# A change to a kernel

A Trainium2 kernel in raw Bass. Each change is traced through the code before it is run; then its result is given, and at the end why.

## The inputs

From the reference program:

~~~python
D_MODEL = 1024
BATCH = 1
SEQ = 256
DEPTH = 2
HEAD_DIM = 64
MOBA_HEADS = (D_MODEL // 2) // HEAD_DIM
MOBA_WIDTH = MOBA_HEADS * HEAD_DIM
DIFF_HEADS = (D_MODEL // 2) // (2 * HEAD_DIM)
DIFF_V_DIM = 2 * HEAD_DIM
DIFF_WIDTH = DIFF_HEADS * DIFF_V_DIM
MIX_WIDTH = MOBA_WIDTH + DIFF_WIDTH
IN_WIDTH = 3 * MOBA_WIDTH + 3 * DIFF_WIDTH
MOBA_BLOCK = 256
MOBA_TOPK = 3
MOBA_Q_CHUNK = 64
DENSE_Q_BLOCK = 128
ROPE_THETA = 500000.0
ROPE_DIM = HEAD_DIM // 4
D_FF = -(-(8 * D_MODEL) // (3 * 256)) * 256
N_MOD = 6
EPS = 1e-6
N_MEM = 256
D_MIX = D_MODEL
SB_HEADS = 8
SB_HEAD_DIM = (D_MIX // 2) // SB_HEADS
SB_WIDTH = SB_HEADS * SB_HEAD_DIM
SB_BLOCK = 128
RET_HEADS = 4
RET_HEAD_DIM = (D_MIX // 2) // RET_HEADS
RET_WIDTH = RET_HEADS * RET_HEAD_DIM
RET_CHUNK = 128
ROPE_BASE = 10000.0
IN_COLS = 3 * SB_WIDTH + 4 * RET_WIDTH
XA_HEADS = 4
XA_HEAD_DIM = D_MODEL // XA_HEADS
PEER_HEADS = 8
PEER_NKEYS = 128
PEER_N_EXPERTS = PEER_NKEYS * PEER_NKEYS
PEER_DQ = 256
def setup_inputs(seed=0):
    out = dict(first_inputs(seed))
    for name, value in second_inputs(seed + 1).items():
        if name != "x":
            out[name + "_2"] = value
    return out
def setup_inputs(seed=0):
    import zlib
    import numpy as np
    out = dict(_drawn_inputs(seed))
    spreads = {}
    factors = {'norm_mix': 3.203,
     'moba_q_norm': 5.181,
     'moba_k_norm': 5.237,
     'moba_out_norm': 3.075,
     'diff_q_norm': 4.977,
     'diff_k_norm': 4.772,
     'diff_subln': 3.96,
     'norm_ffn': 3.014,
     'mix_norm_2': 3.706,
     'sb_norm_2': 4.706,
     'ret_norm_2': 6.039,
     'xa_norm_2': 8.0,
     'mem_norm_2': 8.0,
     'peer_norm_2': 10.475,
     'final_norm_2': 31.993}
    for name, (base, spread) in spreads.items():
        noise = np.random.default_rng([zlib.crc32(name.encode()), seed]).standard_normal(out[name].shape)
        drawn = base * np.exp(spread * noise) if base else spread * noise
        out[name] = __import__('jax').numpy.asarray(drawn.astype(out[name].dtype))
    for name, factor in factors.items():
        out[name] = (out[name] * factor).astype(out[name].dtype)
    return out
~~~

## The kernel

This version passes the check below. Parts that the changes do not touch are left out, as marked.

~~~python
import math
from contextlib import ExitStack
import numpy as np
import concourse.bass as bass
from concourse import mybir
P = 128
F32 = mybir.dt.float32
F32R = mybir.dt.float32r
U32 = mybir.dt.uint32
BF16 = mybir.dt.bfloat16
F16 = mybir.dt.float16
I32 = mybir.dt.int32
# ... lines 13 to 20 left out
UN = 2048
# ... lines 22 to 52 left out
class Waits:
    def __init__(self, e):
        self.e, self.past = e, {}
    def wait_ge(self, sem, value):
        if self.past.get(sem, 0) < value:
            self.past[sem] = value
            self.e.wait_ge(sem, value)
class Banks:
# ... lines 61 to 64 left out
    def take(self, key, b):
        if b is None:
            b = 4 + self.turn % 4
            self.turn += 1
        before = self.held.get(b)
# ... lines 70 to 72 left out
    def pair(self, key):
# ... lines 74 to 76 left out
        before = [self.held.get(b), self.held.get(b + 1)]
# ... lines 78 to 128 left out
def program(nc, a, out):
# ... lines 130 to 142 left out
    HT = Halves(at("ht", 57344, 2 * UN, F32R)[:, :])
# ... lines 144 to 156 left out
    def psum(key):
        return bank[banks.where.get(key, 0)]
    def parts(key):
        b = banks.where.get(key, 0)
# ... lines 161 to 238 left out
    ends = {("mix1", l): first["wout", l] + 3 for l in range(DEPTH)}
    ends.update({("ffn", l): first["ffn", l] + 32 for l in range(DEPTH)})
    ends.update({("mix2", l): first["wout2", l] + 3 for l in range(DEPTH)})
    ends.update({("x", l): first["wo", l] + 3 for l in range(DEPTH)})
    ends.update({("peer", l): first["pv", l] + 63 for l in range(DEPTH)})
    chain = [("mix1", 0), ("ffn", 0), ("mix1", 1), ("ffn", 1)] + [(x, l) for l in range(DEPTH) for x in ("mix2", "x", "peer")]
    before = {x: ends[y] for x, y in zip(chain[1:] + ["end"], chain)}
# ... lines 246 to 270 left out
    def fence(on, stage):
        on.wait_ge(*lo.at(min(before[stage] + 1, total - 1)))
        if stage == ("mix2", 0):
            on.wait_ge(*d_kvout[1].at(1))
    def normed(on, name, c):
        if name[0] in ("mix1", "ffn"):
            on.wait_ge(*part_lo.at((*name, c // 2)))
        else:
            on.wait_ge(*took_v.at((*name, c // 2) if c % 2 else (*name, c // 2, "even")))
# ... lines 280 to 283 left out
    def added(on, stage, i):
        if stage[0] in ("mix1", "ffn"):
            on.wait_ge(*(p_add if i < 2 else normal).at((*stage, "x", i)))
        else:
            on.wait_ge(*took_v.at(("y", *stage, i)))
    def y_done(on, stage, i):
        on.wait_ge(*unit.at(ends[stage] if i == 3 else ("y", *stage, i)))
# ... lines 291 to 294 left out
    def region(on, l, u):
        if u < 12:
            for t in range(2):
                on.wait_ge(*d_spill[t].at(l))
            normed(on, ("pn", l), 7)
# ... lines 300 to 306 left out
    def tensor(e, on):
# ... lines 308 to 342 left out
        def gate_row(l, g, bs=(None, None), part=(0, 1)):
            on.wait_ge(*mac.at((l, 1 + g, 7)))
            for q in part:
                b = clear(("mg", l, g, q), bs[q])
                e.matmul(bank[b][:, :], ONES, MACC[l, 1 + g][:, g * 1024 + q * 512:g * 1024 + (q + 1) * 512], start=True,
                         stop=True).then_inc(*modsum.mark((l, "gate", g, q)))
# ... lines 349 to 353 left out
        def wide_unit(key, M, ready, between=None, head=False):
# ... lines 355 to 358 left out
            for n, q in ((n, q) for q in range(8) for n in range(2)) if head else ((n, q) for n in range(2) for q in range(8)):
# ... lines 360 to 365 left out
                if (n, q) == (0, 7) and between is not None:
                    between()
# ... lines 368 to 375 left out
        def a_unit(key, M, ready, between=None, b=None, head=False):
            k = take()
            b = clear(key, b)
            h, w = whi(k).rearrange("p (k n) -> p k n", k=8), wlo(k).rearrange("p (k n) -> p k n", k=8)
            o = [bank[b][:, n * 256:(n + 1) * 256] for n in range(2)]
            c = [slice(n * 128, (n + 1) * 128) for n in range(2)]
            for n, q in ((n, q) for q in range(8) for n in range(2)) if head else ((n, q) for n in range(2) for q in range(8)):
                if n == 0:
                    ready(q)
                e.matmul(o[n], h[:, q, c[n]], M.hi[:, q], start=n == 0 and q == 0, stop=False,
                         skip_group_check=True)
                m = e.matmul(o[n], h[:, q, c[n]], M.lo[:, q], start=False, stop=False,
                             skip_group_check=True)
                if (n, q) == (0, 7) and between is not None:
                    between()
            m.then_inc(*hi_read.mark(k))
            on.wait_ge(*lo.at(k))
            for n in range(2):
                for q in range(8):
                    m = e.matmul(o[n], w[:, q, c[n]], M.hi[:, q], start=False, stop=q == 7,
                                 skip_group_check=True)
            m.then_inc(*unit.mark(k))
            return k
        def b_unit(keys, M, half, ready, b=(None, None), between=None):
            k = take()
            if half == 0:
                for t in range(2):
                    clear(keys[t], b[t])
            h, w = whi(k).rearrange("p (k n) -> p k n", k=4), wlo(k).rearrange("p (k n) -> p k n", k=4)
            for pair in range(2):
                ready(4 * half + 2 * pair + 1)
                for t in range(2):
                    for q in (2 * pair, 2 * pair + 1):
                        o = slice(t * 128, (t + 1) * 128)
                        e.matmul(psum(keys[t])[:, :], M.hi[:, half * 4 + q, o], h[:, q, :], start=half == 0 and q == 0,
                                 stop=False, skip_group_check=True)
                        m = e.matmul(psum(keys[t])[:, :], M.lo[:, half * 4 + q, o], h[:, q, :], start=False, stop=False,
                                     skip_group_check=True)
            m.then_inc(*hi_read.mark(k))
            if between is not None:
                between()
            on.wait_ge(*lo.at(k))
            for t in range(2):
                for q in range(4):
                    o = slice(t * 128, (t + 1) * 128)
                    m = e.matmul(psum(keys[t])[:, :], M.hi[:, half * 4 + q, o], w[:, q, :], start=False,
                                 stop=half == 1 and q == 3, skip_group_check=True)
            m.then_inc(*unit.mark(k))
        def c_unit(stage, M, o, opens, closes, ready, between=None):
            k = take()
            h, w = whi(k).rearrange("p (k n) -> p k n", k=2), wlo(k).rearrange("p (k n) -> p k n", k=2)
            ready()
            def high(i):
                if opens:
                    clear(("y", *stage, i), i)
                for q in range(2):
                    x = slice(i // 2 * 128, i // 2 * 128 + 128)
                    c = slice(i % 2 * 512, (i % 2 + 1) * 512)
                    e.matmul(bank[i][:, :], M.hi[:, o + q, x], h[:, q, c], start=opens and q == 0, stop=False,
                             skip_group_check=True)
                    m = e.matmul(bank[i][:, :], M.lo[:, o + q, x], h[:, q, c], start=False, stop=False,
                                 skip_group_check=True)
                if i == 3:
                    m.then_inc(*hi_read.mark(k))
            def low(i):
                for q in range(2):
                    x = slice(i // 2 * 128, i // 2 * 128 + 128)
                    m = e.matmul(bank[i][:, :], M.hi[:, o + q, x], w[:, q, i % 2 * 512:(i % 2 + 1) * 512], start=False,
                                 stop=closes and q == 1, skip_group_check=True)
                if i == 3:
                    m.then_inc(*unit.mark(k))
                elif closes:
                    m.then_inc(*unit.mark(("y", *stage, i)))
            if closes:
                on.wait_ge(*lo.at(k))
                for i in range(4):
                    if i == 3 and between is not None:
                        between()
                    high(i)
                    low(i)
# ... lines 456 to 461 stand in the diff
        def turn(name, q, src, dg, b=None):
            b = clear((*name, q), b)
            for k in range(2):
                for t in range(2):
                    o = bank[b][:, k * 256 + t * 128:k * 256 + t * 128 + 128]
                    x = src[:, t * 1024 + (2 * q + k) * 128:t * 1024 + (2 * q + k + 1) * 128]
                    if dg is None:
                        m = e.transpose(o, x, IDN)
                    else:
                        m = e.matmul(o, x, dg[:, t * 128:(t + 1) * 128], start=True, stop=True)
            m.then_inc(*turned.mark((*name, q)))
        def turn_rows(name, t):
            for q in range(4):
                if t == 0:
                    clear((*name, q))
                added(on, prior[name], 2 * t + q // 2)
                for k in range(2):
                    c = 2 * q + k
                    m = e.transpose(psum((*name, q))[:, k * 256 + t * 128:k * 256 + t * 128 + 128],
                                    XA[:, t * 1024 + c * 128:t * 1024 + (c + 1) * 128], IDN)
                if t:
                    m.then_inc(*turned.mark((*name, q)))
        def turn_all(name, src, dg):
            on.wait_ge(*normal.at((*name, "diag")))
            for q in range(4):
                turn(name, q, src, dg)
        def first_mixer(l):
            name = ("mix1", l)
            if l == 0:
                warm(name, 7)
                turn_all(("m", 0), MEM, DG[1])
                for i in range(3):
                    if i == 2:
                        turn_all(name, XA, DG[0])
                    a_unit(("K", 0, i), MT, lambda q: normed(on, ("m", 0), q), b=i - 1 if i == 2 else None)
                modulation(0)
                a_unit(("K", 0, 3), MT, lambda q: normed(on, ("m", 0), q), b=2)
            else:
                gate_row(1, 0, (0, 1))
                warm(name, 6)
                turn_all(name, XA, DG[0])
            def turn_query(n):
                for t in range(2):
                    b = clear(("qt", l, n, t), (n * 2 + t) % 4)
                    on.wait_ge(*roped_v.at((l, n, "rope")))
                    for c in range(4):
                        m = e.transpose(bank[b][:, c * 128:(c + 1) * 128],
                                        ag(PRQ + n * 1024 + t * 512 + c * 128, 128), IDN)
                    m.then_inc(*turned.mark(("qt", l, n, t)))
            for nb in range(6):
                keys = [("q", l, nb, t) for t in range(2)]
                b_unit(keys, HT, 0, lambda q: normed(on, name, q))
                if l and nb == 2:
                    for t in range(2):
                        on.wait_ge(*d_mem[t].at(l))
                    for q in range(4):
                        turn(("m", l), q, MEM, DG[1], q)
                if nb >= 3:
                    turn_query(nb - 3)
                b_unit(keys, HT, 1, lambda q: normed(on, name, q))
            turn_query(3)
            def scores(nq, hs):
                last = l == 0 and nq and hs[0] == 6
                of = [bank[clear(("s", l, nq, h), 4 + h % 2 if last else None)] for h in hs]
                on.wait_ge(*took_a.at(("qt", l, nq, 1)))
                on.wait_ge(*took_a.at(("qt", l, nq + 1, 1)))
                on.wait_ge(*v_set.at("masks"))
                def rows(n, h, first, count):
                    return AG[64 * (h % 2):64 * (h % 2) + 64, QKT + n * 1024 + h // 2 * 256 + first:][:, 0:count]
                for o, h in zip(of, hs):
                    e.matmul(o[:, 0:128], rows(nq, h, 0, 128), rows(nq + 1, h, 0, 128), start=True, stop=False,
                             skip_group_check=True)
                for o, h in zip(of, hs):
                    e.matmul(o[:, 128:384], rows(nq, h, 128, 128), rows(nq + 1, h, 0, 256), start=False, stop=False,
                             skip_group_check=True)
                for o, h in zip(of, hs):
                    e.matmul(o[:, :].rearrange("p (a n) -> p a n", a=2)[:, :, 0:128], IDNB[:, :],
                             MASKB[:, :].unsqueeze(1).broadcast_to([P, 2, 128]), start=False, stop=True,
                             skip_group_check=True).then_inc(*scored.mark(("s", l, nq, h)))
            def turn_weights(i):
                b = clear(("pt", l, i), {9: 0, 10: 1, 11: 4}.get(i) if l == 0 else None)
                if i < 8:
                    on.wait_ge(*took_a.at(("s", l, 0, i)))
                else:
                    on.wait_ge(*v_soft.at(("w", l, i)))
                p = ag(PR + (i % 4) * 384, 384)
                for j in range(3):
                    m = e.transpose(bank[b][:, j * 128:(j + 1) * 128], p[:, j * 128:(j + 1) * 128], IDN)
                m.then_inc(*turned.mark(("pt", l, i)))
            def values(i):
                o, c, d, of = (0, i * 64, 64, 0) if i < 8 else (2 if l else 6, (i - 8) * 128, 128, 1)
                if i in (0, 8):
                    for t in range(2):
                        clear(("o", l, i // 4 + t), o + t)
                on.wait_ge(*took_a.at(("pt", l, i)))
                on.wait_ge(*took_a.at(("q", l, 4 + of, 1)))
                pt = ag(PTR + (i % 4) * 384, 384)
                v = [ag(PRV + of * 1024 + t * 512 + c, d) for t in range(2)]
                e.matmul(bank[o][:, c:c + d], pt[:, 0:128], v[0], start=True, stop=True)
                e.matmul(bank[o + 1][:, c:c + d], pt[:, 128:256], v[0], start=True, stop=False)
                e.matmul(bank[o + 1][:, c:c + d], pt[:, 256:384], v[1], start=False, stop=True).then_inc(
                    *valued.mark(("o", l, i)))
            def step(i):
                if i < 8:
                    if i % 2 == 0:
                        scores(0, (i, i + 1))
                elif i < 12:
                    scores(2, (2 * (i - 8), 2 * (i - 8) + 1))
                if l == 0 and i == 13:
                    for q in range(2):
                        out_part(("o1", l), OO, q, 5 - 5 * q)
                if 2 <= i < 14:
                    turn_weights(i - 2)
                if 3 <= i < 15:
                    values(i - 3)
                if l and i >= 14:
                    out_part(("o1", l), OO, i - 14)
            def fill(f):
                if f < 4:
                    def ready(q):
                        normed(on, ("m", l), q)
                        if q % 4 == 3:
                            step(f * n)
                    b_unit([("V", l, f // 2, t) for t in range(2)], MT, f % 2, ready, b=(2, 3),
                           between=None if l else lambda: step(f * n + 1))
                else:
                    a_unit(("K", l, f - 4), MT, lambda q: normed(on, ("m", l), q), lambda: step(f * n),
                           (2, 3, 0, 1)[f - 4])
                if (f + 1) * n < 12 or l:
                    step((f + 1) * n - 1)
            n = 2 if l else 3
            for f in range(8 if l else 4):
                fill(f)
            for i in range(16 if l else 11, 16):
                step(i)
            project(("o1", l), ("mix1", l), OO)
        def out_part(name, o, q, b=None):
# ... lines 599 to 613 stand in the diff
            warm(name, 6)
            turn_all(name, XA, DG[0])
            def down(i):
                c_unit(name, HID, (i % 2) * 2, i == 0, i == 10, lambda: on.wait_ge(*part_lo.at(("hid", l, i))))
            for i in range(11):
                wide_unit(("g", l, i), HT, lambda q: normed(on, name, q), head=i == 0)
                wide_unit(("u", l, i), HT, lambda q: normed(on, name, q))
                if l == 0 and i in (8, 9):
                    b = banks.where["g", 0, i]
                    column_turns(1, 0, (2 * i - 16, 2 * i - 15), (b, b + 1))
                if i:
                    down(i - 1)
            down(10)
        def second_mixer(l):
            name = ("mix2", l)
            if l == 0:
                turn_rows(name, 0)
            turn_rows(name, 1)
            def ready(q):
                normed(on, name, q)
            def rows():
                b = clear(("rows", l), 0)
                on.wait_ge(*normal.at((*name, "diag")))
                e.matmul(bank[b][:, 0:256], ONES, DG[0], start=True, stop=True).then_inc(*turned.mark(("rows", l)))
            def logits(c):
                for h in (2 * c, 2 * c + 1):
                    clear(("sb", l, h), 2 + h % 2)
                on.wait_ge(*took_v.at(("f", l, 2 * (c // 2) + 1)))
                for i in range(3):
                    for h in (2 * c, 2 * c + 1):
                        p0 = 64 * (h % 2)
                        q = AG[p0:p0 + 64, SBQ + c * 256 + (i > 0) * 128:][:, 0:128]
                        k = AG[p0:p0 + 64, SBK + c * 256 + (i > 1) * 128:][:, 0:128]
                        m = e.matmul(bank[2 + h % 2][:, i * 128:(i + 1) * 128], k, q, start=i == 0, stop=True,
                                     skip_group_check=True)
                        if i == 2:
                            m.then_inc(*scored.mark(("sb", l, h)))
            def sticks(h):
                b = 2 + h % 2
                s = ag(RING + (h % 4) * 768 + 384, 384)
                tneg, oneg = ag(TN, 128), ag(TN + 128, 128)
                on.wait_ge(*p_keep.at(("soft", l, h)))
                on.wait_ge(*d_k2.at(l))
                for i in range(3):
                    o = slice(i * 128, (i + 1) * 128)
                    m = e.matmul(bank[b][:, o], tneg, s[:, o], start=False, stop=i != 1, skip_group_check=True)
                    if i == 1:
                        m = e.matmul(bank[b][:, o], oneg, s[:, 256:384], start=False, stop=True, skip_group_check=True)
                m.then_inc(*scored.mark(("stick", l, h)))
            def stick_values(h):
                if h == 0:
                    clear(("ov", l, 0), 0)
                    clear(("ov", l, 1), 1)
                on.wait_ge(*p_keep.at(("exp", l, h)))
                on.wait_ge(*took_a.at(("sv", l, 1)))
                w = ag(RING + (h % 4) * 768, 384)
                o = slice(h * 64, h * 64 + 64)
                v = [ag(SBV + t * 512 + h * 64, 64) for t in range(2)]
                e.matmul(bank[0][:, o], w[:, 0:128], v[0], start=True, stop=True)
                e.matmul(bank[1][:, o], w[:, 128:256], v[0], start=True, stop=False)
                e.matmul(bank[1][:, o], w[:, 256:384], v[1], start=False, stop=True).then_inc(*valued.mark(("sb", l, h)))
            def retention_scores(c):
                of = [bank[clear(("ret", l, 2 * c + j))] for j in range(2)]
                on.wait_ge(*p_mul.at(("r", l, 3)))
                q, k = ([[AG[64 * j:64 * j + 64, x + c * 512 + i * 256:][:, 0:256] for i in range(2)] for j in range(2)]
                        for x in (RQ, RK))
                for i in range(2):
                    for j in range(2):
                        e.matmul(of[j][:, 0:256], k[j][i][:, 0:128], q[j][i], start=i == 0, stop=i == 1,
                                 skip_group_check=True)
                for i in range(2):
                    for j in range(2):
                        m = e.matmul(of[j][:, 256:384], k[j][i][:, 128:256], q[j][i][:, 128:256], start=i == 0,
                                     stop=i == 1, skip_group_check=True)
                        if i == 1:
                            m.then_inc(*scored.mark(("ret", l, 2 * c + j)))
            def retention_values(h):
                if h == 0:
                    clear(("ov", l, 2), 2)
                    clear(("ov", l, 3), 3)
                on.wait_ge(*took_v.at(("ret", l, h)))
                on.wait_ge(*took_a.at(("rv", l, 1)))
                w = ag(RT + h * 384, 384)
                v = [ag(RV + t * 512 + h * 128, 128) for t in range(2)]
                o = slice(h * 128, h * 128 + 128)
                e.matmul(bank[2][:, o], w[:, 0:128], v[0], start=True, stop=True)
                e.matmul(bank[3][:, o], w[:, 128:256], v[0], start=True, stop=False)
                e.matmul(bank[3][:, o], w[:, 256:384], v[1], start=False, stop=True).then_inc(*valued.mark(("ret", l, h)))
            for i in range(14):
                if i < 4:
                    a_unit(("f", l, i), HT, ready, head=i == 0)
                    if i == 1:
                        rows()
                elif i < 6:
                    b_unit([("sv", l, t) for t in range(2)], HT, i - 4, ready)
                elif i < 10:
                    a_unit(("r", l, i - 6), HT, ready)
                elif i < 12:
                    b_unit([("rv", l, t) for t in range(2)], HT, i - 10, ready)
                else:
                    b_unit([("rg", l, t) for t in range(2)], HT, i - 12, ready)
                for h in {6: (0, 1), 7: (2, 3), 9: (4, 5), 10: (6, 7)}.get(i, ()):
                    stick_values(h)
                if i in (3, 5, 7, 9):
                    sticks(i - 3)
                    sticks(i - 2)
                if i in (2, 4, 6, 8):
                    logits(i // 2 - 1)
                if i == 11:
                    retention_scores(0)
                if i == 12:
                    retention_values(0)
                    retention_values(1)
                    retention_scores(1)
                if i == 13:
                    retention_values(2)
                    retention_values(3)
            out_part(("o2", l), OO2, 0)
            out_part(("o2", l), OO2, 1)
            project(("o2", l), ("mix2", l), OO2, lambda: turn_rows(("x", l), 0))
        def cross(l):
            name = ("x", l)
            turn_rows(name, 1)
            def memory():
                on.wait_ge(*d_kv.at(l))
            def query(h):
                wide_unit(("xq", l, h), HT, lambda q: normed(on, name, q), head=h == 0)
            def score(h):
                b = clear(("xs", l, h))
                on.wait_ge(*took_v.at(("xq", l, h)))
                memory()
                for t in range(2):
                    for i in range(2):
                        o = (2 * h + i) * 256
                        m = e.matmul(bank[b][:, t * 256:(t + 1) * 256], ag(QTX + o + t * 128, 128), ag(KT + o, 256),
                                     start=i == 0, stop=i == 1, skip_group_check=True)
                m.then_inc(*scored.mark(("xs", l, h)))
            def turn_weights(h):
                b = clear(("xt", l, h))
                on.wait_ge(*v_soft.at(("xw", l, h)))
                p = ag(PB + (h % 3) * 512, 512)
                for i in range(2):
                    for t in range(2):
                        m = e.transpose(bank[b][:, i * 256 + t * 128:i * 256 + t * 128 + 128],
                                        p[:, t * 256 + i * 128:t * 256 + i * 128 + 128], IDN)
                m.then_inc(*turned.mark(("xt", l, h)))
            def values(h):
                b = clear(("xo", l, h))
                on.wait_ge(*took_a.at(("xt", l, h)))
                memory()
                pt = ag(PTB + (h % 2) * 512, 512)
                for i in range(2):
                    for j in range(2):
                        m = e.matmul(bank[b][:, i * 256:(i + 1) * 256], ag(VM + j * 1024 + h * 256 + i * 128, 128),
                                     pt[:, j * 256:(j + 1) * 256], start=j == 0, stop=j == 1, skip_group_check=True)
# ... lines 769 to 775 stand in the diff
            query(2)
            score(1)
            turn_weights(0)
            query(3)
            score(2)
            turn_weights(1)
            values(0)
            score(3)
            turn_weights(2)
            values(1)
            project(0)
            turn_weights(3)
            values(2)
            project(1)
            values(3)
            project(2)
            project(3)
        def peer(l):
            name = ("peer", l)
            turn_rows(name, 1)
            def ready(q):
                normed(on, ("pn", l), q)
            def turn_normed(q):
                on.wait_ge(*took_a.at(("xn", l, 1)))
                turn(("pn", l), q, XN2, None, (q + 1) % 4)
            for i in range(9):
                if i < 8:
                    wide_unit(("pq", l, i), RAWT, lambda q: normed(on, name, q), head=i == 0)
                else:
                    wide_unit(("a", l, 0), HT, ready)
                if i:
                    h = i - 1
                    b = clear(("ps", l, h), h % 4)
                    on.wait_ge(*took_v.at(("pq", l, h)))
                    on.wait_ge(*d_keys.at(l))
                    for t in range(2):
                        for p in range(2):
                            m = e.matmul(bank[b][:, (t * 2 + p) * 128:(t * 2 + p + 1) * 128],
                                         ag(QT + (2 * h + p) * 256 + t * 128, 128), ag(KY + (2 * h + p) * 128, 128),
                                         start=True, stop=True)
                    m.then_inc(*scored.mark(("ps", l, h)))
                for q in {1: (0, 1, 2), 2: (3,)}.get(i, ()):
                    turn_normed(q)
            def gate(half, g):
                w = OH[half][g % len(OH[half])]
                A = w[:, 0:1024].rearrange("p (t i) -> p t i", t=8)
                B = w[:, 1024:2048].rearrange("p (c t j) -> p c t j", t=8, c=2)
                b = clear(("hot", l, half, g), 4 * half + g % 4)
                on.wait_ge(*hot.at((l, half, g)))
                for i in range(8):
                    for c in range(2):
                        m = e.matmul(bank[b][:, i * 64:(i + 1) * 64], A[:, i], B[:, c, i], start=c == 0, stop=c == 1)
                m.then_inc(*gated.mark((l, half, g)))
            plan = Gates()
            for u in range(64):
                if u == GATES:
                    for t in range(2):
                        b = clear(("top", l, t), t)
                        on.wait_ge(*top.at((l, "final")))
                        for i in range(3):
                            m = e.transpose(bank[b][:, i * 128:(i + 1) * 128], ag(II + (t * 3 + i) * 128, 128), IDN)
                        m.then_inc(*turned.mark(("top", l, t)))
                if u == 58:
                    while plan.left():
                        for g in plan.step(2)[0]:
                            gate(0, g)
                due = plan.step(pace(u))[0] if GATES < u < 58 else []
                def between():
                    for g in due:
                        gate(0, g)
                if u:
                    wide_unit(("a", l, u), HT, ready, between)
            plan = Gates()
            for v in range(64):
                if v < 31:
                    for g in plan.step(1 if v else 2)[0]:
                        gate(1, g)
                if v == 31:
                    while plan.left():
# ... lines 855 to 861 stand in the diff
        for l in range(DEPTH):
            second_mixer(l)
            cross(l)
            peer(l)
    def scalar(e, on):
        at, used = [0], [0]
        def upto(k):
            while at[0] <= min(k, total - 1):
                j = at[0]
                at[0] += 1
                u = place_of[j]
                landed(on, u)
                if j >= NSP:
                    on.wait_ge(*hi_read.at(j - NSP))
                    on.wait_ge(*lo.at(j - NSP))
                e.activation(whi(j), slot[u][0], ACT.Copy).then_inc(*hi.mark(j))
        def take():
            k = used[0]
            used[0] += 1
            upto(k + 1)
            return k
        def squares(name, slot_, src, junk, ready, part=range(4)):
            ss = ST[:, 16 * slot_:16 * slot_ + 4]
            for i in part:
                ready(i)
                if i >= 2:
                    on.wait_ge(*squared.at((*name, i - 2)))
                e.activation(junk[:, (i % 2) * 512:(i % 2 + 1) * 512], src[:, i * 512:(i + 1) * 512], ACT.Square,
                             scale=1.0 / 32, accum_out=ss[:, i:i + 1]).then_inc(*squared.mark((*name, i)))
        def turn_scaled(key, scale, M, free):
            on.wait_ge(*turned.at(key))
            free()
            for k in range(2):
                c = 2 * key[-1] + k
                e.activation(M.hi[:, c], psum(key)[:, k * 256:(k + 1) * 256], ACT.Copy,
                             scale=scale[:, c:c + 1]).then_inc(*took_a.mark(key))
        def split(dst, src, key):
            e.activation(dst, pair(src), ACT.Copy).then_inc(*part_hi.mark(key))
        def apart(dst, key, k):
            on.wait_ge(*unit.at(k))
            e.copy(pair(dst), parts(key)[0]).then_inc(*took_a.mark(key))
        def turn_moved(name, l, part, free):
            bias, scale = shifts(l, part)
            for q in range(4):
                if q % 2:
                    ps = psum((*name, q))
                    on.wait_ge(*turned.at((*name, q)))
                    on.wait_ge(*took_v.at(("mc", l, part)))
                    free()
                    for k in range(2):
                        c = 2 * q + k
                        e.activation(TMP[:, c * 256:(c + 1) * 256], ps[:, k * 256:(k + 1) * 256], ACT.Identity,
                                     scale=scale[:, c:c + 1], bias=bias[:, c:c + 1]).then_inc(*took_a.mark((*name, q)))
                    on.wait_ge(*took_a.at((*name, q)))
                else:
                    on.wait_ge(*took_v.at((*name, q)))
                free()
                split(HT.hi[:, 2 * q:2 * q + 2], TMP[:, q * 512:(q + 1) * 512], (*name, q))
        def copy(dst, key, ready):
            ready()
            e.copy(dst, psum(key)[:, :]).then_inc(*took_a.mark(key))
        def head_squares(name, os, sqs, ready):
            for t in range(2):
                ready(t)
                e.activation(sqs[t], os[t], ACT.Square).then_inc(*a_soft.mark((*name, "sq", t)))
        def softmax(key, spans, scales, dst, st):
            on.wait_ge(*v_soft.at((*key, "nb")))
            for i, (c0, c1) in enumerate(spans):
                nb, sm = ST[:, st + 3 * i + 1:st + 3 * i + 2], ST[:, st + 3 * i + 2:st + 3 * i + 3]
                e.activation(dst[:, c0:c1], psum(key)[:, c0:c1], ACT.Exp, bias=nb, scale=scales[i],
                             accum_out=sm).then_inc(*took_a.mark(key))
        def memory_key(k, i):
            key = ("K", 0, i)
            on.wait_ge(*unit.at(k))
            e.copy(ag(OO + i * 512, 512), psum(key)[:, :]).then_inc(*took_a.mark(key))
        def out_parts(name, l, qs):
            g = COLS[:, l * 64 + 16:l * 64 + 24] if name[0] == "o1" else gcols(l, 1)
            for q in qs:
                turn_scaled((*name, q), g, HT, lambda: on.wait_ge(*unit.at(last_h[0])))
        last_h = [0]
        def first_mixer(l):
            name = ("mix1", l)
# ... lines 944 to 965 left out
            for nb in range(6):
# ... lines 967 to 973 left out
                for t in range(2):
                    key = ("q", l, nb, t)
                    on.wait_ge(*unit.at(k))
                    if nb < 4:
                        normed(on, name, 7)
# ... lines 979 to 1083 left out
        def second_mixer(l):
            name = ("mix2", l)
# ... lines 1086 to 1090 left out
            for q in range(4):
                turn_scaled((*name, q), gcols(l, 0), HT, lambda: on.wait_ge(*unit.at(last_h[0])))
# ... lines 1093 to 1157 left out
        def cross(l):
# ... lines 1159 to 1164 left out
            for q in range(4):
                turn_scaled((*name, q), gcols(l, 2), HT, lambda: on.wait_ge(*unit.at(last_h[0])))
# ... lines 1167 to 1210 left out
        def peer(l):
            name = ("peer", l)
# ... lines 1213 to 1229 left out
            for i in range(9):
# ... lines 1231 to 1235 left out
                for q in {2: (0, 1, 2), 3: (3,)}.get(i, ()):
                    turn_scaled(("pn", l, q), gcols(l, 4), HT, lambda: on.wait_ge(*unit.at(last_h[0])))
# ... lines 1238 to 1250 left out
            def split_weights(v):
                if v < 64:
                    on.wait_ge(*took_v.at(("hot", l, v // 32, 31)))
                    on.wait_ge(*unit.at(mm1 if v < 2 else mm1 + v - 1))
                    split(HT.hi[:, (v % 2) * 2:(v % 2) * 2 + 2], ag(v * 512, 512), ("w", l, v))
# ... lines 1256 to 1285 left out
        squares(("mix1", 0), 0, XA, XN[:, 0:1024], lambda i: on.wait_ge(*d_x[i // 2].at(0)))
# ... lines 1287 to 1291 left out
        for l in range(DEPTH):
            second_mixer(l)
            cross(l)
            peer(l)
        squares(("end",), 0, XA, XN2[:, 0:1024], lambda i: (fence(on, "end"), added(on, ("peer", 1), i)))
    def vector(e, on):
# ... lines 1298 to 1344 left out
        def gate_row(l, g):
            on.wait_ge(*d_gate[g].at(l))
            for q in range(2):
                key = ("mg", l, g, q)
                sl = slice(q * 512, (q + 1) * 512)
                on.wait_ge(*modsum.at((l, "gate", g, q)))
                e.tensor_tensor(GATE[g][:, sl], psum(key)[:, :], GATE[g][:, sl], ALU.add).then_inc(*took_v.mark(key))
# ... lines 1352 to 1384 left out
        def turn_moved(name, l, part, free, between=None):
# ... lines 1386 to 1396 left out
            if between is not None:
                between()
            for q in range(4):
                split(HT, 2 * q, TMP[:, q * 512:(q + 1) * 512], (*name, q))
                if q == 0:
                    moved(2)
        def add(stage, gate):
            late = []
            for i in range(4):
                key = ("y", *stage, i)
                xs = ag((i // 2) * 1024 + (i % 2) * 512, 512)
                y_done(on, stage, i)
                if gate is None:
# ... lines 1410 to 1418 left out
                e.tensor_tensor(xs, TMP[:, i * 512:(i + 1) * 512], xs, ALU.add).then_inc(*normal.mark((*stage, "x", i)))
# ... lines 1420 to 1443 left out
        def out_parts(name, l, qs):
            g = COLS[:, l * 64 + 16:l * 64 + 24] if name[0] == "o1" else gcols(l, 1)
            for q in qs:
                rest((*name, q), g, HT)
        def first_mixer(l):
            name = ("mix1", l)
# ... lines 1450 to 1458 left out
            def rope(n):
# ... lines 1460 to 1480 left out
                normed(on, name, 7)
# ... lines 1482 to 1488 left out
            for nb in range(6):
                take()
                if nb == 0:
                    if l:
                        gate_row(1, 0)
# ... lines 1494 to 1588 left out
            if l == 0:
                gate_row(0, 0)
# ... lines 1591 to 1595 left out
        def feed_forward(l):
# ... lines 1597 to 1605 left out
            for i in range(11):
# ... lines 1607 to 1609 left out
                if i == 0:
                    gate_row(l, 1)
# ... lines 1612 to 1627 left out
        def second_mixer(l):
            name = ("mix2", l)
            def since():
                fence(on, name)
            for q in range(4):
                rest((*name, q), gcols(l, 0), HT)
# ... lines 1634 to 1706 left out
        def cross(l):
# ... lines 1708 to 1710 left out
            for q in range(4):
                rest((*name, q), gcols(l, 2), HT)
# ... lines 1713 to 1867 left out
        def one_hot(l, half, g):
# ... lines 1869 to 1876 left out
            if half:
                on.wait_ge(*unit.at(ends["peer", l] - 64))
# ... lines 1879 to 1901 left out
        def peer(l):
            name = ("peer", l)
# ... lines 1904 to 1908 left out
            def some(us):
                us += spent[0]
                while us > 0:
                    cost = next(steps, None)
                    if cost is None:
# ... lines 1914 to 1916 left out
            for i in range(9):
# ... lines 1918 to 1922 left out
                for q in {2: (0, 1, 2), 3: (3,)}.get(i, ()):
                    rest(("pn", l, q), gcols(l, 4), HT)
# ... lines 1925 to 1947 left out
            def split_weights(v):
                if v < 64:
                    split(HT, (v % 2) * 2, ag(v * 512, 512), ("w", l, v))
# ... lines 1951 to 1995 left out
        def rotations():
# ... lines 1997 to 1999 left out
            for c, s, sign in ((0, 0, None), (1, 0, None), (2, 1, -1.0), (3, 1, None)):
                if sign is None:
# ... lines 2002 to 2046 left out
        diag(("mix1", 0), 0, lambda: None)
# ... lines 2048 to 2053 left out
        for l in range(DEPTH):
            second_mixer(l)
            cross(l)
            peer(l)
# ... lines 2058 to 2063 left out
    def gpsimd(e, on):
# ... lines 2065 to 2073 left out
        def add(stage):
            for i in range(2):
                xs = ag(i * 512, 512)
                on.wait_ge(*took_v.at(("y", *stage, i)))
                e.tensor_tensor(xs, TMP[:, i * 512:(i + 1) * 512], xs, ALU.add).then_inc(*p_add.mark((*stage, "x", i)))
        def first_mixer(l):
            if l:
                inverse(("mix1", l), 0)
# ... lines 2082 to 2088 left out
            add(("mix1", l))
# ... lines 2090 to 2092 left out
        def second_mixer(l):
            inverse(("mix2", l), 0)
# ... lines 2095 to 2129 left out
        def peer(l):
            inverse(("peer", l), 0)
# ... lines 2132 to 2140 left out
        inverse(("mix1", 0), 0)
# ... lines 2142 to 2144 left out
        for l in range(DEPTH):
            second_mixer(l)
            inverse(("x", l), 0)
            peer(l)
        inverse(("end",), 0)
    def sync(e, on):
# ... lines 2151 to 2205 left out
        def feed_forward(l):
            if l == 0:
# ... lines 2208 to 2211 left out
                on.wait_ge(*took_v.at(("y", "mix1", 0, 3)))
# ... lines 2213 to 2216 left out
        def second_mixer(l):
            fence(on, ("mix2", l))
# ... lines 2219 to 2227 left out
        def peer(l):
            name = ("peer", l)
# ... lines 2230 to 2267 left out
        for l in range(DEPTH):
# ... lines 2269 to 2271 left out
            peer(l)
# ... lines 2273 to 2373 left out
~~~

## The check

Each version is built for the chip and then run in the instruction-level simulator with its race detector on. The run must end, and the outputs must be finite and agree with the reference within bounds. A version can fail by a data race, a semaphore race, a deadlock, NaN or inf, wrong values, a read of memory that it has not written, or a refusal by the build. The simulator fills memory that was never written with NaN and refuses most reads of bytes that still belong to an earlier tile.

## Change 1, to the kernel above

~~~diff
--- before.py
+++ after.py
@@ -456,6 +456,8 @@
                 return
             for i in range(4):
                 high(i)
+            if between is not None:
+                between()
             on.wait_ge(*lo.at(k))
             for i in range(4):
                 low(i)
@@ -599,15 +601,16 @@
             on.wait_ge(*normal.at((*name, "scaled", q // 2)))
             turn(name, q, ag(o, 2048), None, b)
         def project(name, stage, o, between=None):
+            def turn_rest():
+                for q in (2, 3):
+                    out_part(name, o, q, 4 + q if stage == ("mix1", 0) else None)
             for i in range(4):
-                c_unit(stage, HT, i * 2, i == 0, i == 3, lambda: normed(on, name, 2 * i + 1), between)
+                c_unit(stage, HT, i * 2, i == 0, i == 3, lambda: normed(on, name, 2 * i + 1),
+                       {1: turn_rest, 3: between}.get(i))
+                if i == 1 and stage == ("mix1", 0):
+                    gate_row(0, 0, (4, 5))
                 if i == 2 and stage[0] == "mix1":
                     column_turns(stage[1], 1, range(4), range(4, 8))
-                if i == 1:
-                    if stage == ("mix1", 0):
-                        gate_row(0, 0, (4, 5))
-                    for q in (2, 3):
-                        out_part(name, o, q, 4 + q if stage == ("mix1", 0) else None)
         def feed_forward(l):
             name = ("ffn", l)
             gate_row(l, 1, (0, 1))
@@ -769,7 +772,7 @@
                 m.then_inc(*valued.mark(("xo", l, h)))
             def project(h):
                 c_unit(name, MT, h * 2, h == 0, h == 3, lambda: on.wait_ge(*took_v.at(("xo", l, h))),
-                       lambda: turn_rows(("peer", l), 0))
+                       None if h < 3 else lambda: turn_rows(("peer", l), 0))
             query(0)
             query(1)
             score(0)
@@ -855,7 +858,7 @@
                         for g in plan.step(1)[0]:
                             gate(1, g)
                 c_unit(name, HT, (v % 2) * 2, v == 0, v == 63, lambda: on.wait_ge(*part_lo.at(("w", l, v))),
-                       None if l else lambda: turn_rows(("mix2", 1), 0))
+                       None if l or v < 63 else lambda: turn_rows(("mix2", 1), 0))
         for l in range(DEPTH):
             first_mixer(l)
             feed_forward(l)
~~~

### Trace

1. Hunks in order.
 - c_unit, non-closing path: after the four `high(i)` and before `on.wait_ge(*lo.at(k))`, `between()` is now called if given. It touches the tensor queue only, around banks 0 to 3.
 - project: the new `turn_rest` issues `out_part` for q = 2, 3 (banks 6 and 7 in ("mix1", 0), rotating otherwise). It is handed to c_unit 1, and the caller's `between` goes only to c_unit 3. `gate_row(0, 0, (4, 5))` stays after c_unit 1, and the two old `out_part` calls after it are removed.
 - cross.project: `None if h < 3`.
 - peer: `None if l or v < 63`.

2. Which c_unit calls can now reach the new call? Before, `between` was used only under `if closes`, so callers could pass it to every unit. Now a non-closing unit would run it.
 - cross: h = 0, 1, 2 pass None; h = 3 has `closes` true and passes turn_rows(("peer", l), 0). It runs once.
 - peer: v = 0 to 62 pass None. v = 63 closes and, for l = 0, passes turn_rows(("mix2", 1), 0). It runs once.
 - feed_forward's `down` passes nothing, so the default None holds.
 - project: i = 0 and 2 get None from `.get(i)`, i = 1 gets turn_rest, and i = 3 gets the caller's between. For mix1 that is None; for mix2 it is turn_rows(("x", l), 0), inside the closing branch at bank 3.
 No call is duplicated or lost.

3. Does the closing branch still return before the new lines? The context line `return` stands just above `for i in range(4): high(i)`. For i = 3, `closes` is true, so the function leaves before the second `between()`.

4. Names. `turn_rest` uses `out_part`, `name`, `o` and `stage`, all arguments or siblings in scope. Its own loop variable q is local. The dictionary `{1: turn_rest, 3: between}` is built each trip. The lambda `normed(on, name, 2 * i + 1)` is called inside the same trip, so i is right: 1, 3, 5, 7.

5. Order on the tensor queue for ("mix1", 0).
 - Old: unit 1 highs, lo wait, lows, gate_row in banks 4 and 5, out_part 2 in bank 6, out_part 3 in bank 7.
 - New: unit 1 highs, out_part 2, out_part 3, lo wait, lows, gate_row.
 Each `out_part` needs `normal.at((*name, "scaled", 1))` and a `clear` of its bank. Unit 2 still starts with normed(name, 5), which needs q = 2, issued earlier now. Unit 3 needs q = 3.

6. Do the banks collide? Banks 6 and 7 last held ("o", 0, 2) and ("o", 0, 3) from `values` with o = 6. The intervening explicit uses are out_part 0 in bank 5, out_part 1 in bank 0, c_unit 0's clears of banks 0 to 3, and pt 10, 11 in banks 1, 4. None takes 6 or 7. The clear for the two turns therefore still names the same previous holders. The open group of unit 1 sits in banks 0 to 3, so the turns cannot clear its has_written bits: the Trainium skill's PSUM page limits that clearing to the bank written, on the written quadrants. The partial sums survive until the lows, which have start=False.

7. gate_row in banks 4 and 5: its holders are pt 11 (bank 4) and out_part 0 (bank 5), as before. column_turns takes 4 to 7 after unit 2, after both gate_row and the turns. The hand-over order per bank is unchanged.

8. Rotating banks, for l = 1 and mix2: out_part 2 and 3 call `clear` with None, so `b = 4 + self.turn % 4`. Unit 1 has `opens` false and takes no bank; no other None take lies between the old place and the new one. The same two banks come out in the same order.

9. Semaphore counts. The turns mark `turned`; the lows mark `unit`; the gate marks `modsum`. The order inside `turned` is still q = 0, 1, 2, 3; inside `unit` it is k ascending; `modsum` has no other mark moved across. `hi_read.mark(k)` is attached in high(3), before the turns, so the slot release for highs comes no later.

10. Do consumers overwrite what unit 1 still reads? For q = 2, 3 `turn_scaled` writes `M.hi[:, c]` with c = 4 to 7, and the vector side's `rest` gets the same q. Unit 1's lows read `M.hi[:, o + q]` with o = 2, so chunks 2 and 3. These are disjoint. The earlier readers of chunks 4 to 7 are guarded on the scalar side by `unit.at(last_h[0])`, a wait not tied to the moved place.

11. Could the move deadlock? Two waits change direction: scaled 1 must now be reached before unit(k1), and, in mix1 layer 0, before modsum for gate (0, 0).
 - Vector waiting modsum in its gate_row: that call stands late in its first_mixer (`if l == 0: gate_row(0, 0)`), after the omitted attention part. Old code needed lo(k1) on the tensor queue before gate_row, so lo(k1) does not wait behind modsum.
 - Scaled 1 depends on the attention values in banks 6 and 7 (layer 0), all issued before project starts, and out_part 1 already came earlier with scaled 0.
 - The lines that issue scaled 1, and those that fix how far ahead vector prepares lows, are left out. A cycle would need scaled 1 to sit behind a wait for unit(k1) or modsum; no printed line shows that.

12. If vector consumes gate_row before out_parts 2 and 3, does it block? PE passes both turns without waiting for their consumers, then meets lo(k1), then issues the gate matmuls, and only then waits at unit 2 for normed 5. Vector is released. If vector consumes the turns first, they are already issued. Both orders progress, given scaled 1.

13. mix2: scaled 1 there follows retention_values and the stick values, issued before project. Unit 1's highs hold no resource these need. The same holds for l = 1 of mix1, where out_part 0 and 1 run in steps 14 and 15.

14. Weighing. Values, banks, counts and flags all follow as before; the callers that relied on non-closing units ignoring `between` were all altered. The riskiest new access is the transposes of out_part 2 and 3 in the middle of unit 1's accumulation, closed by banks 6 and 7 (or 4 to 7) being disjoint from `bank[i]`, i = 0 to 3. The remaining doubt is a deadlock through the unseen place of scaled 1. The forecast is that the version passes.

Verdict before the run: it passes the check (chance of passing: 84 in 100).

### Result

The version passed the check.

## Why change 1 passed

A near version deadlocked:

~~~text
DeadlockException: Deadlock detected!
simulate(): machine quiescent with 28 timeline(s) still parked — deadlock:
  core 0 I-10407: parked on SemWait { wait: SyncWait { sync_type: semaphore, id: 158, ant_name: Some("dve_norm"), wait_mode: sem_ge_imm, wait_value: Some(99), wait_reg: None }, receive_overhead_ns: 35 }
  core 0 I-16022: parked on SemWait { wait: SyncWait { sync_type: semaphore, id: 154, ant_name: Some("dve_took"), wait_mode: sem_ge_imm, wait_value: Some(191), wait_reg: None }, receive_overhead_ns: 29 }
[cut]
~~~

From that version to this one:

~~~diff
--- before.py
+++ after.py
@@ -773,5 +773,5 @@
             def project(h):
                 c_unit(name, MT, h * 2, h == 0, h == 3, lambda: on.wait_ge(*took_v.at(("xo", l, h))),
-                       lambda: turn_rows(("peer", l), 0))
+                       None if h < 3 else lambda: turn_rows(("peer", l), 0))
             query(0)
             query(1)
@@ -859,5 +859,5 @@
                             gate(1, g)
                 c_unit(name, HT, (v % 2) * 2, v == 0, v == 63, lambda: on.wait_ge(*part_lo.at(("w", l, v))),
-                       None if l else lambda: turn_rows(("mix2", 1), 0))
+                       None if l or v < 63 else lambda: turn_rows(("mix2", 1), 0))
         for l in range(DEPTH):
             first_mixer(l)
~~~

`between` used to run only inside `if closes`, so callers could hand it to every unit. The new `if between is not None: between()` in the open path would run it in every non-closing unit as well. The lines that keep this right are `None if h < 3` in cross, `None if l or v < 63` in peer and `{1: turn_rest, 3: between}.get(i)` in project.

The near version lacked the first two. In cross, unit h = 0 would call `turn_rows(("peer", l), 0)` before its own low products. `turn_rows` waits in `added` on `took_v.at(("y", *stage, i))`, if `prior` (its table is left out) gives the cross stage. Vector reaches that mark only after `y_done`, which waits on `unit.at(("y", *stage, i))`. The tensor queue increments that only in `low(i)` of the unit with `closes`, behind the parked wait. With that entry, the circle follows from the code.

The message shows I-16022 parked on `dve_took` at 191, likely this wait; I-10407 on `dve_norm` is likely a later consequence. The part of the message shown names neither the engine that is parked nor a source line. The peer call at v = 0, l = 0, has the same form, but lies behind cross.

`turn_rest` is safe in the open path: its values were issued before `project`, and its banks are apart from banks 0 to 3.

On a chip. No chip run of this version is shown, and a pass in the simulator leaves that open.

The trace in hindsight. The forecast was right. Step 2 decided it: it saw that a non-closing unit would now run `between`, and counted one call each at h = 3 and v = 63. It did not follow what an early call would wait on, which the near version's run supplies: a deadlock. The pass settles in the simulator the doubt left in steps 11 and 14, that "scaled 1" might sit behind unit 1 or the gate row; step 11 rested there on left-out lines. Whether the vector engine takes `gate_row` or out parts 2 and 3 first is likewise not printed; step 12 allowed for either order, and the pass agrees with it.

To carry over. When a helper begins to run a callback on a path that used to ignore it, list every caller that passes one and check whether the callback waits for something that only the helper's last call produces.
